# A change to a kernel

A Trainium2 kernel in raw Bass. Each change is traced through the code before it is run; then its result is given, and at the end why.

## The inputs

From the reference program:

~~~python
D_MODEL = 1024
BATCH = 1
SEQ = 512
DEPTH = 2
DEC_BATCH = 8
DEC_SEQ = 8
PAST_LEN = 256
PAGE_SIZE = 128
HEAD_DIM = 64
CONV_K = 4
RMS_EPS = 1e-6
MLP_HIDDEN = 4 * D_MODEL
QUERY_BLOCK = 128
N_AB = (DEPTH + 1) // 2
N_CD = DEPTH // 2
SSM_HEADS = D_MODEL // 64
SSM_HEAD_DIM = 64
SSM_INNER = SSM_HEADS * SSM_HEAD_DIM
SSM_GROUPS = 2
SSM_STATE = 128
SSM_CONV_DIM = SSM_INNER + 2 * SSM_GROUPS * SSM_STATE
SSM_CHUNK = 128
NSA_HEADS = D_MODEL // 64
NSA_KV_HEADS = 2
NSA_REP = NSA_HEADS // NSA_KV_HEADS
NSA_BLOCK = 64
NSA_TOPK = 16
NSA_WINDOW = 512
NSA_CMP_HIDDEN = 256
GDN_HEADS = D_MODEL // 128
GDN_HEAD_DIM = 128
GDN_WIDTH = GDN_HEADS * GDN_HEAD_DIM
GDN_CHUNK = 64
DIL_PATTERNS = ((128, 1), (512, 4), (2048, 16))
DIL_GROUPS = len(DIL_PATTERNS)
DIL_HEADS_PER_GROUP = 8
AB_IN = SSM_INNER + SSM_CONV_DIM + SSM_HEADS + NSA_HEADS * HEAD_DIM + 6 * NSA_KV_HEADS * HEAD_DIM + 3 * NSA_HEADS
AB_MIX = SSM_INNER + NSA_HEADS * HEAD_DIM
NEG = -1e30
~~~

The reference program's inputs, by name, type and shape:

~~~text
x_prompt: float32 [1, 512, 1024]
x_sample: float32 [8, 8, 1024]
cache_ssm_conv: float32 [1, 8, 3, 1536]
state_ssm: float32 [1, 8, 16, 64, 128]
cache_nsa_kv: float32 [1, 20, 128, 4, 2, 64]
cache_nsa_win_kv: float32 [1, 8, 256, 2, 2, 64]
cache_gdn_conv: float32 [1, 8, 3, 3072]
state_gdn: float32 [1, 8, 8, 128, 128]
cache_dil0_kv: float32 [1, 8, 128, 2, 8, 64]
cache_dil1_kv: float32 [1, 8, 256, 2, 8, 64]
cache_dil2_kv: float32 [1, 8, 256, 2, 8, 64]
page_table: int32 [8, 2]
norm_mix_pre: float32 [2, 1024]
norm_mix_post: float32 [2, 1024]
norm_mlp_pre: float32 [2, 1024]
norm_mlp_post: float32 [2, 1024]
mlp_w1: float32 [2, 1024, 4096]
mlp_w2: float32 [2, 4096, 1024]
ab_w_in: float32 [1, 1024, 4416]
ab_w_out: float32 [1, 2048, 1024]
ssm_conv_w: float32 [1, 4, 1536]
ssm_conv_b: float32 [1, 1536]
ssm_dt_bias: float32 [1, 16]
ssm_a_log: float32 [1, 16]
ssm_d: float32 [1, 16]
ssm_norm_w: float32 [1, 1024]
nsa_pe_k: float32 [1, 64, 64]
nsa_pe_v: float32 [1, 64, 64]
nsa_ck_w1: float32 [1, 4096, 256]
nsa_ck_w2: float32 [1, 256, 64]
nsa_cv_w1: float32 [1, 4096, 256]
nsa_cv_w2: float32 [1, 256, 64]
cd_w_in: float32 [1, 1024, 8720]
cd_w_out: float32 [1, 1536, 1024]
gdn_conv_w: float32 [1, 4, 3072]
gdn_dt_bias: float32 [1, 8]
gdn_a_log: float32 [1, 8]
gdn_norm_w: float32 [1, 128]
~~~

## The kernel

This version passes the check below. Parts that the changes do not touch are left out, as marked.

~~~python
from contextlib import ExitStack, contextmanager
import numpy as np
import concourse.bass as bass
from concourse import mybir
F32 = mybir.dt.float32
F32R = mybir.dt.float32r
I32 = mybir.dt.int32
ALU = mybir.AluOpType
ACT = mybir.ActivationFunctionType
AX = mybir.AxisListType
P = 128
D = 1024
KT = D // P
SEQ = 512
NB, NS = 8, 8
TS = NB * NS
NT = SEQ // P
# ... lines 18 to 24 left out
HD = 64
EPS = 1e-6
HID = 4 * D
NEG = -1e30
# ... lines 29 to 36 left out
DH = 8
DW = DH * HD
# ... lines 39 to 62 left out
def stage(nc, *names):
    at = nc.next_id()
    sems = [nc.alloc_semaphore(f"{name}_{at}") for name in names]
    with nc.Block(no_gpsimd_drain=True) as block:
        yield (block, *sems)
    nc.clear_and_free_semaphores(sems)
    nc.all_engine_barrier()
# ... lines 70 to 81 left out
    K.at = {}
# ... lines 83 to 145 left out
    K.chunks = plan
    K.end, K.split_at, K.split_chunks = [], [], []
    done = 0
    for n, (_, _, units, split, _) in enumerate(plan):
# ... lines 150 to 154 left out
    K.hi_sent = K.lo_sent = 0
# ... lines 156 to 159 left out
    K.high_slot, K.high_free, held = [], [], {}
    for i, n in enumerate(K.split_chunks):
        at = i % (HIGHS + 2) if n in wide else i % HIGHS
# ... lines 163 to 170 left out
    at = K.high_slot[i]
# ... lines 172 to 177 left out
        kt, cols, _, _, parts = K.chunks[n]
# ... lines 179 to 212 left out
    act.activation(ss, ss, ACT.Ln, scale=1.0 / n, bias=K.eps[0:ss.shape[0], :]).then_inc(link, 1)
    act.wait_ge(link, 1)
    return act.activation(ss, ss, ACT.Exp, scale=-0.5)
# ... lines 216 to 307 left out
            def _(pool):
                pool.memset(K.HT[:, :, TOK:TP], 0.0).then_inc(padded, 1)
                pool.wait_ge(padded, 1)
                pool.tensor_copy(K.HH[:, :, TOK:TP], K.HT[:, :, TOK:TP]).then_inc(padded, 1)
                pool.wait_ge(padded, 2)
                pool.tensor_copy(K.HTr[:, :, TOK:TP], K.HT[:, :, TOK:TP]).then_inc(padded, 1)
                split_low(K, pool, 0)
# ... lines 315 to 332 left out
        last = split_products(pe, K.PS[0:rows, 2 * pair, 0:n],
                              [((K.HH[:, k, x], K.HTr[:, k, x]), (wh[:, k, :], wl[:, k, :])) for k in range(KT)])
    return last
def project(nc, K, name, units, masks=None):
# ... lines 337 to 344 left out
        def _(sp):
            fill_ring(K, sp, units[-1][0] + RING)
        @block.gpsimd
        def _(pool):
            if masks:
                masks.draw(pool)
            split_low(K, pool, units[-1][0] + 1)
        @block.tensor
        def _(pe):
            for i, (chunk, mode, at, eng, _) in enumerate(units):
                if i == 0 or units[i - 1][0] != chunk:
                    W = split_wait(K, pe, chunk)
                if i >= 4:
                    e = units[i - 4][3]
                    pe.wait_ge(sem[e], done_by[e][i - 3])
                proj_matmuls(K, pe, W, mode, at, i % 4).then_inc(K.mm, 1)
        def evacuate(eng, name_):
            for i, (chunk, mode, at, e, evac) in enumerate(units):
                if name_ == "act" and (i == 0 or units[i - 1][0] != chunk):
                    split_high(K, eng, chunk + 1)
                if e == name_:
                    eng.wait_ge(K.mm, first + i + 1)
                    evac(eng, i % 4, at).then_inc(sem[e], 1)
        @block.scalar
        def _(act):
            evacuate(act, "act")
        @block.vector
        def _(dve):
            if masks:
                masks.build(K, dve)
            evacuate(dve, "dve")
# ... lines 376 to 396 left out
            def _(sp):
                XS = K.YT[:, 0:KT, :].rearrange("p k n -> p (k n)").rearrange("p (t d) -> p t d", t=TT)
                sp.dma_start(XS[:, 0:NT, :], K.x_prompt[0].rearrange("(t p) d -> p t d", p=P)).then_inc(K.x_in, 16)
                sp.dma_start(XS[0:TS, NT, :], K.x_sample.rearrange("b s d -> (b s) d")).then_inc(K.x_in, 16)
                fill_ring(K, sp, RING - 1)
            @block.scalar
            def _(act):
                for i, w in enumerate((K.norm_mix_pre[0], K.norm_mlp_pre[0], K.norm_mix_pre[1], K.norm_mlp_pre[1],
                                       K.norm_mix_post[0], K.norm_mlp_post[0], K.norm_mix_post[1], K.norm_mlp_post[1])):
                    act.dma_start(K.norm_rows[i * KT:(i + 1) * KT, :], w.rearrange("(k p) -> k p", p=P)).then_inc(K.small_in, 16)
                load_conv_rows(act, K, K.conv_rows, K.ssm_conv[0], K.ssm_conv_w[0], K.ssm_conv_b[0], [(0, 0, SCONV)], K.small_in)
                act.dma_start(K.table[:], K.page_table.rearrange("b n -> (b n)").unsqueeze(0)).then_inc(K.table_in, 16)
# ... lines 409 to 462 left out
        do = Chain(dve, self.link)
# ... lines 464 to 488 left out
        self.diff, self.xr, self.fi, self.pi, self.t1, self.t2, self.lo = (
            ctx.enter_context(nc.sbuf_tensor(f"l_{n}", [P, P], I32)) for n in ("diff", "xr", "fi", "pi", "t1", "t2", "lo"))
# ... lines 491 to 496 left out
        do = Chain(dve, self.link)
# ... lines 498 to 510 left out
        self.step, self.half = tmp("step", [P, 1]), tmp("half", [P, 1])
# ... lines 512 to 524 left out
        do = Chain(dve, self.link)
# ... lines 526 to 558 left out
    for to, at, n in cols:
# ... lines 560 to 565 left out
        last = pe.transpose(K.PS[:, bank, c * n:(c + 1) * n], rows[0:n, c * P:(c + 1) * P], K.ident[0:n, 0:n])
# ... lines 567 to 574 left out
    before = K.end[first - 1] if first else 0
# ... lines 576 to 579 left out
        def _(sp):
            fill_ring(K, sp, last_chunk + RING)
        @block.gpsimd
        def _(pool):
            for j in range(2):
                pool.memset(XC[:, j, 0:CONVK - 1], 0.0).then_inc(zeroed, 1)
            pool.memset(SX[:, :, TOK:TP], 0.0).then_inc(zeroed, 1)
            split_low(K, pool, last_chunk + 1)
        @block.tensor
        def _(pe):
            for u in range(n_ch):
                if u % 2 == 0:
                    W = split_wait(K, pe, first + u // 2)
                if u >= 4:
                    pe.wait_ge(raw_ready, 4 * (u - 3))
                proj_matmuls(K, pe, W, "T", u % 2, u % 4).then_inc(K.mm, 1)
# ... lines 596 to 650 left out
        last = pe.transpose(K.PS[0:27, 5 + c // 4, (c % 4) * P:(c % 4 + 1) * P], keep[:, c, :], K.ident[:])
    return last
def store_conv_state(K, sp, rows, out_p, out_s, cols):
    for to, at, n in cols:
# ... lines 655 to 660 left out
        last = split_products(pe, K.PS[0:n, bank + b, 0:HALF],
                              [((wh[:, k, :], wl[:, k, :]), (K.HH[:, k, half_of(b)], K.HTr[:, k, half_of(b)])) for k in range(KT)])
# ... lines 663 to 687 left out
        sm = [sb(f"s_sm{i}", [P, TT * SH]) for i in range(3)]
# ... lines 689 to 701 left out
                def _(sp):
                    fill_ring(K, sp, K.at["dt"] + RING)
                    sp.wait_ge(kept_out, 3)
                    store_conv_state(K, sp, rows, K.o_ssm_conv_p[0], K.o_ssm_conv_s[0], cols)
                    sp.wait_ge(K.state_out, 16 * K.n_state_out)
                @block.gpsimd
                def _(pool):
                    pool.memset(DTT[:, TOK:TP], 0.0).then_inc(padded, 1)
                    split_low(K, pool, K.at["dt"] + 1)
# ... lines 711 to 915 left out
    HP = SH // 2
# ... lines 917 to 1025 left out
        units = [(c, t) for c in range(4) for t in range(TT)]
        before = K.end[chunk - 1]
        with stage(nc, "z_silu", "z_used") as (block, z_silu, z_used):
            @block.sync
            def _(sp):
                fill_ring(K, sp, chunk + 3 + RING)
            @block.gpsimd
            def _(pool):
                masks.draw(pool)
                split_low(K, pool, chunk + 4)
            @block.tensor
            def _(pe):
                for i, (c, t) in enumerate(units):
                    if t == 0:
                        W = split_wait(K, pe, chunk + c)
                    if i >= 4:
                        pe.wait_ge(z_silu, i - 3)
                    proj_matmuls(K, pe, W, "N", t, i % 4).then_inc(K.mm, 1)
# ... lines 1044 to 1054 left out
            def _(dve):
                masks.build(K, dve)
                for i, (c, t) in enumerate(units):
                    n = TILES[t][1]
                    y = Y[0:n, t, c * QW:(c + 1) * QW]
                    dve.wait_ge(z_silu, i + 1)
                    dve.tensor_tensor(y, y, SZ[0:n, i % 2, :], ALU.mult).then_inc(z_used, 1)
# ... lines 1062 to 1069 left out
            def _(act):
                act.dma_start(nw[:], K.ssm_norm_w[0].rearrange("(k p) -> p k", p=P),
                              allow_slow_non_contiguous=True).then_inc(nw_in, 16)
                for t in range(TT):
                    if t:
                        act.wait_ge(sq_done, t)
                    act.activation(SQ[:], Y[:, t, :], ACT.Square, accum_out=ss[:, t:t + 1]).then_inc(sq_done, 1)
                inv_rms(act, K, ss[:], D, sq_done, TT, rs_link).then_inc(rs_done, 1)
# ... lines 1078 to 1100 left out
SCALE = HD ** -0.5
# ... lines 1102 to 1127 left out
        units = []
# ... lines 1129 to 1288 left out
        S = sb("c_S", [P, NT, NH, NBLK])
        mx = sb("c_mx", [P, NT, NH])
        sm = sb("c_sm", [P, NT, NH])
# ... lines 1292 to 1309 left out
            def _(pool):
                split_low(K, pool, K.at["mix", 0] + 1)
            @block.scalar
            def _(act):
                split_high(K, act, K.at["mix", 0] + 1)
                act.wait_ge(s_ready, 1)
                act.activation(flat, flat, ACT.Exp, scale=SCALE).then_inc(exp_done, 1)
# ... lines 1317 to 1336 left out
def nsa_prompt(nc, K, QT, KV, KTT, VCZ, PCT, GT):
    units = [(m, i, j) for m in range(REP) for i in range(NT) for j in range(2)]
    N = len(units)
    with ExitStack() as ctx:
        def sb(name, shape):
            return ctx.enter_context(nc.sbuf_tensor(name, shape, F32))
        E = sb("p_E", [P, 3, 2, SEQ])
        PT = K.HT[:].rearrange("p k n -> p (k n)")[:, 0:2048].rearrange("p (a b t n) -> p a b t n", a=2, b=2, t=NT)
        mx = sb("p_mx", [P, 3, 2])
        sm = sb("p_sm", [P, 3, 2])
        with stage(nc, "s_mm", "nm_ready", "exp_done", "rg_ready", "p_even", "p_odd", "turned", "t_act", "t_dve", "pv_done",
# ... lines 1348 to 1350 left out
            def _(sp):
                sp.dma_start(K.o_nsa_win_s[0, :, 0:PAST - NS].rearrange("b r k g d -> b r (k g d)"),
                             K.nsa_win[0, :, NS:].rearrange("b r k g d -> b r (k g d)")).then_inc(K.kept, 16)
                for o, c, w in ((K.o_dil_s[0], K.dil[0], 128), (K.o_dil_s[1], K.dil[1], PAST),
                                (K.o_dil_s[2], K.dil[2], PAST)):
                    sp.dma_start(o[0, :, 0:w - NS].rearrange("b r k h d -> b r (k h d)"),
                                 c[0, :, NS:].rearrange("b r k h d -> b r (k h d)")).then_inc(K.kept, 16)
# ... lines 1358 to 1404 left out
            def _(act):
                def evacuate(u):
                    i = units[u][1]
                    act.wait_ge(turned, u + 1)
                    if u >= 2:
                        act.wait_ge(pv_done, u - 1)
                    act.copy(PT[:, u % 2, 0, 0:i + 1, :].rearrange("p k n -> p (k n)"), K.PS[:, 4, 0:(i + 1) * P]).then_inc(t_act, 1)
                for u in range(N):
# ... lines 1413 to 1419 left out
                    for g in range(2):
                        act.activation(E[:, u % 3, g, 0:L], K.PS[:, 2 * (u % 2) + g, 0:L], ACT.Exp, scale=SCALE,
                                       bias=mx[:, u % 3, g:g + 1], accum_out=sm[:, u % 3, g:g + 1]).then_inc(exp_done, 1)
# ... lines 1423 to 1425 left out
            def _(pool):
                for u in range(N):
                    L = (units[u][1] + 1) * P
                    pool.wait_ge(rg_ready, u + 1)
                    pool.tensor_scalar(E[:, u % 3, 0, 0:L], E[:, u % 3, 0, 0:L], sm[:, u % 3, 0:1], None,
                                       ALU.mult).then_inc(p_even, 1)
            @block.vector
            def _(dve):
                do = Chain(dve, dve_link)
                def front(u):
# ... lines 1436 to 1445 left out
                def back(u):
# ... lines 1447 to 1454 left out
                def evacuate(u):
                    i = units[u][1]
                    dve.wait_ge(turned, u + 1)
                    if u >= 2:
                        dve.wait_ge(pv_done, u - 1)
                    dve.tensor_copy(PT[:, u % 2, 1, 0:i + 1, :].rearrange("p k n -> p (k n)"), K.PS[:, 5, 0:(i + 1) * P]).then_inc(t_dve, 1)
                def y(m):
                    dve.wait_ge(pv_done, 2 * NT * (m + 1))
                    dve.tensor_copy(K.YT[:, 8 + m, 0:SEQ], K.PS[:, 6 + m % 2, :]).then_inc(y_out, 1)
# ... lines 1464 to 1473 left out
def nsa_sample(nc, K, QT, KV, KTT, KCT, VCS, GS):
    NK = PAST + TS
    with ExitStack() as ctx:
        def sb(name, shape):
            return ctx.enter_context(nc.sbuf_tensor(name, shape, F32))
# ... lines 1479 to 1487 left out
        sm = sb("q_sm", [P, 3])
        with stage(nc, "old_in", "old_in_odd", "zeroed", "k_turned", "q_ready", "s_mm", "nm_ready", "exp_done", "p_ready", "turned",
# ... lines 1490 to 1493 left out
            def _(sp):
                for b in range(NB):
                    if b >= 2:
                        sp.wait_ge(pv_done, b - 1)
                    s = (old_in, old_in_odd)[b % 2]
                    sp.dma_start(old[:, b % 2, 0], K.past[b, :, 256:512].rearrange("(n p) c -> p n c", p=P)).then_inc(s, 16)
                    sp.dma_start(old[:, b % 2, 1], K.nsa_win[0, b].rearrange("(n p) k g d -> p n (k g d)", p=P)).then_inc(s, 16)
            @block.gpsimd
            def _(pool):
                pool.memset(Qz[:], 0.0).then_inc(zeroed, 1)
# ... lines 1504 to 1547 left out
            def _(act):
                for b in range(NB):
# ... lines 1550 to 1552 left out
                    for j in range(2):
                        act.activation(E[:, j, :], K.PS[:, 1 + j, 0:NK], ACT.Exp, scale=SCALE, bias=mx[:, j:j + 1],
                                       accum_out=sm[:, j:j + 1]).then_inc(exp_done, 1)
                    act.activation(Ec[:], K.PS[:, 1, NK:NK + SBLK], ACT.Exp, scale=SCALE, bias=mx[:, 2:3],
                                   accum_out=sm[:, 2:3]).then_inc(exp_done, 1)
            @block.vector
            def _(dve):
                do = Chain(dve, dve_link)
                dve.wait_ge(zeroed, 1)
                def keys(b):
# ... lines 1563 to 1602 left out
        self.M, self.post, self.pre, self.bank = M, post, pre, bank
# ... lines 1604 to 1616 left out
    act.activation(rs, rs, ACT.Ln, scale=1.0 / D, bias=K.eps[:]).then_inc(C.link, 1)
    act.wait_ge(C.link, n)
    act.activation(rs, rs, ACT.Exp, scale=-0.5).then_inc(C.rs, 1)
def chain_x(K, dve, C, b, ks, n=None):
# ... lines 1621 to 1663 left out
def half_product(K, pe, out, wh, wl, c, b, C=None):
# ... lines 1665 to 1673 left out
def layer_tail(nc, K, layer, parts):
# ... lines 1675 to 1678 left out
    before = K.end[mix - 1]
    pieces = [(o, None) for o in range(6)] + [(o, b) for b in range(2) for o in (6, 7)]
# ... lines 1681 to 1688 left out
    with ExitStack() as ctx:
        def sb(name, shape, dt=F32):
            return ctx.enter_context(nc.sbuf_tensor(f"lt{layer}_{name}", shape, dt))
# ... lines 1692 to 1694 left out
        K.WX = sb("WX", [P, 2, KT * CW], F32R)
        AH, ACC = high_low("AH", [P, NA, TOK])
        SQ1 = sb("SQ1", [P, 2, 2, HALF])
        K.SS1, K.SS2 = sb("SS1", [P, 2, HALF]), sb("SS2", [P, 2, HALF])
        K.SQ2 = sb("SQ2", [P, 4, HALF])
# ... lines 1700 to 2072 left out
def gdn(nc, K):
    with ExitStack() as ctx:
        def sb(name, shape):
            return ctx.enter_context(nc.sbuf_tensor(name, shape, F32))
# ... lines 2077 to 2095 left out
def gdn_scalars(nc, K, chunk, C, HW):
    U = TT * GH
    with ExitStack() as ctx:
        def sb(name, shape):
            return ctx.enter_context(nc.sbuf_tensor(name, shape, F32))
        sm = [sb(f"h_sm{i}", [P, U]) for i in range(3)]
# ... lines 2102 to 2112 left out
            def _(sp):
                fill_ring(K, sp, chunk + RING)
                sp.wait_ge(K.x_in, 48)
                for p in range(2):
                    load_conv_rows(sp, K, rows[p], K.gdn_conv[0], K.gdn_conv_w[0], None, gdn_cols(p), conv_in)
            @block.gpsimd
            def _(pool):
                pool.memset(BAT[:, TOK:TP], 0.0).then_inc(padded, 1)
                masks.draw(pool)
                split_low(K, pool, chunk + 1)
# ... lines 2123 to 2180 left out
def norm_over_partitions(nc, K, tiles, high, scale, apply, conv=None):
    N = len(tiles)
    RS = high[:, 0:N * TOK].rearrange("p (s n) -> p s n", s=N)
    with stage(nc, "squared", "summed", "logged", "rs_ready", "used", "kept_turned", "kept_out") as (
# ... lines 2185 to 2188 left out
            def _(sp):
                sp.wait_ge(kept_out, 3)
                store_conv_state(K, sp, rows, K.o_gdn_conv_p[0], K.o_gdn_conv_s[0], cols)
# ... lines 2192 to 2203 left out
        def _(act):
            for b in range(0, N, 4):
# ... lines 2206 to 2209 left out
                act.activation(RS[:, b:b + 4, SEQ:TOK], K.PS[:, 4, 0:4 * TS].rearrange("p (s n) -> p s n", s=4), ACT.Ln,
                               scale=scale, bias=K.eps[:]).then_inc(logged, 1)
# ... lines 2212 to 2215 left out
        def _(dve):
            if conv:
                dve.wait_ge(kept_turned, 1)
                for i in range(3):
                    dve.tensor_copy(rows[0:27, 512 * i:512 * (i + 1)], K.PS[0:27, 5 + i, :]).then_inc(kept_out, 1)
            for i in range(N):
                dve.wait_ge(rs_ready, i // 2 + 1)
                apply(dve, i, RS[:, i, :]).then_inc(used, 1)
def gdn_l2norm(nc, K, SX, high, n, n_q, conv):
    tiles = [SX[:, i, 0:TOK] for i in range(n)]
# ... lines 2226 to 2228 left out
    tiles = [SX[:, i, 0:TOK] for i in range(n)]
# ... lines 2230 to 2238 left out
def gdn_pair(nc, K, C, SX, high, heads, h_base):
    with ExitStack() as ctx:
        def sb(name, shape):
            return ctx.enter_context(nc.sbuf_tensor(f"{name}_{h_base + heads[0]}", shape, F32))
# ... lines 2243 to 2278 left out
        at = [{s: i + 1 for i, s in enumerate(steps)} for steps in (pe_steps, act_steps, dve_steps, pool_steps)]
        PE, AC, DV, PO = at
        with stage(nc, "pe_0", "pe_1", "act_0", "act_1", "dve_0", "dve_1", "pool_0", "pool_1", "s0_in", "dve_link") as (
# ... lines 2282 to 2349 left out
            def _(dve):
# ... lines 2351 to 2398 left out
                for a, b in enumerate(B):
                    dve.wait_ge(pes[a], PE["ss"])
                    dve.tensor_tensor(b.S0, b.S0, K.PSF[:, 2048 * a:2048 * a + NB * P].rearrange("p (b n) -> p b n", b=NB),
                                      ALU.add).then_inc(dves[a], 1)
            @block.tensor
            def _(pe):
# ... lines 2405 to 2411 left out
                def turn(out, src):
                    for t in range(TT):
                        last = pe.transpose(tile_(out, t), tile_(src, t), K.ident[:])
                    return last
# ... lines 2416 to 2426 left out
                for a, b in enumerate(B):
                    pe.wait_ge(dves[a], DV["LT"])
                    turn(b.A, b.k).then_inc(pes[a], 1)
                    pe.wait_ge(dves[a], DV["QKD"])
                    turn(b.Bp, b.v).then_inc(pes[a], 1)
                for a, b in enumerate(B):
                    pe.wait_ge(dves[a], DV["tok"])
                    turn(b.A, b.TT).then_inc(pes[a], 1)
# ... lines 2435 to 2479 left out
                for a, b in enumerate(B):
                    pe.wait_ge(acts[a], AC["VT"])
                    pe.transpose(K.PS[0:TS, b.bank + 3, P:2 * P], b.TM[:, SEQ:TOK], K.ident[:]).then_inc(pes[a], 1)
# ... lines 2483 to 2496 left out
DG = 3
DIL_W = (128, 512, 2048)
OLD = P + PAST + PAST // 2
NEW = DG * TS
def dilated(nc, K):
    HP = DH // 2
    with ExitStack() as ctx:
        def sb(name, shape):
            return ctx.enter_context(nc.sbuf_tensor(name, shape, F32))
        K.MS = sb("MS", [P, OLD])
        K.HM = sb("HM", [P, 2])
        q_tiles = [K.XT[:, i, 0:TOK] for i in range(2 * HP)] + [K.YT[:, 12 + i, 0:TOK] for i in range(HP)]
# ... lines 2509 to 2516 left out
        KD = sb("d_K", [P, DG * HP, TOK])
        V = sb("d_V", [P, TT, DG * DW])
        spare = sb("d_spare", [P, 2048])
        KST = spare[:, 0:2 * DW].rearrange("p (s n) -> p s n", s=2)
        dilated_keys(nc, K, chunk + 2 * DG, KD, KST)
        def v_out(c):
# ... lines 2523 to 2530 left out
def dilated_keys(nc, K, chunk, KD, KST):
    units = [(c, t) for c in range(2 * DG) for t in range(TT)]
    before = K.end[chunk - 1]
    KS = KST.rearrange("p s (e n) -> p (s e) n", e=2)
    with stage(nc, "k_rows", "turned", "k_copied") as (block, k_rows, turned, k_copied):
# ... lines 2536 to 2557 left out
        def _(pool):
            split_low(K, pool, chunk + 2 * DG)
        @block.tensor
        def _(pe):
            def turn(i):
                n = TILES[units[i][1]][1]
                pe.wait_ge(k_rows, i + 1)
                if i >= 2:
                    pe.wait_ge(k_copied, i - 1)
                for h in range(2):
                    last = pe.transpose(K.PS[:, 6 + i % 2, h * P:h * P + n], KS[0:n, i % 4, h * P:(h + 1) * P], K.ident[0:n, 0:n])
                last.then_inc(turned, 1)
            for i, (c, t) in enumerate(units):
# ... lines 2571 to 2574 left out
                proj_matmuls(K, pe, W, "N", t, i % 3).then_inc(K.mm, 1)
                if i:
                    turn(i - 1)
            turn(len(units) - 1)
        @block.scalar
        def _(act):
            sent = [0] * 4
            for i, (c, t) in enumerate(units):
                if t == 0:
                    split_high(K, act, chunk + c + 1)
                n = TILES[t][1]
                act.wait_ge(K.mm, before + i + 1)
                if i >= 4:
                    act.wait_ge(turned, i - 3)
                    act.wait_ge(K.keys_out[i % 4], 16 * sent[i % 4])
                act.copy(KS[0:n, i % 4, :], K.PS[0:n, 2 * (i % 3), 0:QW]).then_inc(k_rows, 1)
                sent[i % 4] += len(stores[i])
        @block.vector
        def _(dve):
            for i, (c, t) in enumerate(units):
                n = TILES[t][1]
                dve.wait_ge(turned, i + 1)
# ... lines 2597 to 2621 stand in the diff
                    w, cc = min(DIL_W[c], SEQ), slice(c * DW, (c + 1) * DW)
                    t0 = (SEQ - w) // P
                    sp.dma_start(K.o_dil_p[c][0, 0, :, 1].rearrange("(t p) h d -> p t (h d)", p=P), V[:, t0:NT, cc])\
                      .then_inc(K.state_out, 16)
                    w = min(DIL_W[c], PAST)
                    for b in range(NB):
                        sp.dma_start(K.o_dil_s[c][0, b, w - NS:, 1].rearrange("s h d -> s (h d)"),
# ... lines 2629 to 2742 stand in the diff
def old_keys(K, V, b):
    return old_rows(K, V, b)[:, 0:4 * DW].rearrange("p (n c) -> p n c", n=4)
def old_values(K, V, b):
    return old_rows(K, V, b)[:, 4 * DW:8 * DW].rearrange("p (n c) -> p n c", n=4)
def load_old(K, sp, out, b, kv, sem):
    sp.dma_start(out[:, 0, :], K.dil[0][0, b, :, kv].rearrange("p h d -> p (h d)")).then_inc(sem, 16)
    sp.dma_start(out[:, 1:3, :], K.dil[1][0, b, :, kv].rearrange("(n p) h d -> p n (h d)", p=P)).then_inc(sem, 16)
    sp.dma_start(out[:, 3, :], K.dil[2][0, b, :, kv].rearrange("(j t) h d -> j t (h d)", t=16)[:, 0:NS, :]).then_inc(sem, 16)
def dilated_sample(nc, K, q_tiles, KD, V, spare):
    HP = DH // 2
    GH2 = DG * HP
    E = V[:, 0:NT, :].rearrange("p t c -> p (t c)")[:, 8 * DW:8 * DW + 2 * (OLD + NEW)].rearrange("p (s n) -> p s n", s=2)
    Qz = spare[:, 0:64 * GH2].rearrange("p (s g r) -> p s g r", s=2, r=32)
    PT = spare[:, 64 * GH2:64 * GH2 + OLD].rearrange("p (n r) -> p n r", n=4)
    o = 64 * GH2 + OLD
    PTn = spare[0:TS, o:o + DG * P].rearrange("p (g r) -> p g r", g=DG)
    O = spare[:, o + DG * P:o + DG * P + P]
    old_at = ((0, 0, P), (1, P, P + PAST), (2, P + PAST, OLD))
    with ExitStack() as ctx:
        mx = ctx.enter_context(nc.sbuf_tensor("v_mx", [P, 2], F32))
        sm = ctx.enter_context(nc.sbuf_tensor("v_sm", [P, 2], F32))
        with stage(nc, "k_turned", "k_copied", "q_ready", "s_mm", "nm_ready", "exp_done", "p_ready", "turned", "t_copied", "tn_copied",
                   "pv_done", "o_out", "o_turned", "y_out", "dve_link") as (
                block, k_turned, k_copied, q_ready, s_mm, nm_ready, exp_done, p_ready, turned, t_copied, tn_copied,
# ... lines 2767 to 2772 stand in the diff
                            sp.wait_ge(k_turned, 4 * (b - 2))
                        load_old(K, sp, old_keys(K, V, b), b, 0, K.old_keys[b % 3])
                    if b >= 2:
                        if b >= 4:
                            sp.wait_ge(pv_done, b - 3)
                        load_old(K, sp, old_values(K, V, b - 1), b - 1, 1, K.old_values[(b - 1) % 3])
            @block.tensor
            def _(pe):
                def turn_keys(b, ns):
                    if ns[0] == 0:
                        pe.wait_ge(K.old_keys[b % 3], 48 * (b // 3 + 1))
                    for n in ns:
                        i = 4 * b + n
                        if i >= 2:
                            pe.wait_ge(k_copied, i - 1)
                        for h in range(HP):
                            last = pe.transpose(K.PS[:, i % 2, h * P:(h + 1) * P], old_keys(K, V, b)[:, n, h * P:(h + 1) * P], K.ident[:])
                        last.then_inc(k_turned, 1)
                def scores(b):
                    pe.wait_ge(q_ready, b + 1)
                    pe.wait_ge(k_copied, 4 * (b + 1))
                    if b:
                        pe.wait_ge(nm_ready, b)
                    for g, a, e in old_at:
                        for h in range(HP):
                            pe.matmul(K.PS[32 * h:32 * h + 32, 2, a:e], Qz[:, b % 2, HP * g + h, :], KD[:, HP * (b % 3) + h, a:e],
                                      start=True, stop=True)
                    for g in range(DG):
                        for h in range(HP):
                            last = pe.matmul(K.PS[32 * h:32 * h + 32, 3, g * TS:(g + 1) * TS], Qz[:, b % 2, HP * g + h, :],
                                             KD[:, HP * g + h, SEQ:TOK], start=True, stop=True)
                    last.then_inc(s_mm, 1)
                def turn(b):
                    pe.wait_ge(p_ready, b + 1)
# ... lines 2807 to 2815 left out
                def values(b):
                    pe.wait_ge(K.old_values[b % 3], 48 * (b // 3 + 1))
# ... lines 2818 to 2830 left out
                    last.then_inc(pv_done, 1)
                def turn_out(b):
                    pe.wait_ge(o_out, b + 1)
                    if b:
                        pe.wait_ge(y_out, b)
                    pe.transpose(K.PS[:, 7, 0:P], O, K.ident[:]).then_inc(o_turned, 1)
# ... lines 2837 to 2850 left out
            def _(act):
                for s in range(NB + 1):
                    if s < NB:
                        for n in range(4):
                            i = 4 * s + n
                            act.wait_ge(k_turned, i + 1)
                            if s >= 3:
                                act.wait_ge(s_mm, s - 2)
                            act.copy(KD[:, HP * (s % 3):HP * (s % 3 + 1), n * P:(n + 1) * P],
                                     K.PS[:, i % 2, :].rearrange("p (h c) -> p h c", h=HP)).then_inc(k_copied, 1)
                    if s >= 1:
                        act.wait_ge(turned, 2 * s - 1)
                        if s >= 2:
                            act.wait_ge(pv_done, s - 1)
                        act.copy(PT.rearrange("p n r -> p (n r)"), K.PS[:, 4, :]).then_inc(t_copied, 1)
                    if s < NB:
                        act.wait_ge(nm_ready, s + 1)
                        act.activation(E[:, s % 2, :], E[:, s % 2, :], ACT.Exp, scale=SCALE, bias=mx[:, s % 2:s % 2 + 1],
                                       accum_out=sm[:, s % 2:s % 2 + 1]).then_inc(exp_done, 1)
            @block.vector
            def _(dve):
# ... lines 2872 to 2879 left out
                def front(b):
                    dve.wait_ge(s_mm, b + 1)
# ... lines 2882 to 2889 left out
                    dve.tensor_scalar(mx[:, b % 2:b % 2 + 1], mx[:, b % 2:b % 2 + 1], -SCALE, None, ALU.mult).then_inc(nm_ready, 1)
                def back(b):
                    dve.wait_ge(exp_done, b + 1)
                    do(dve.reciprocal(sm[:, b % 2:b % 2 + 1], sm[:, b % 2:b % 2 + 1]))
                    dve.tensor_scalar(E[:, b % 2, :], E[:, b % 2, :], sm[:, b % 2:b % 2 + 1], None, ALU.mult).then_inc(p_ready, 1)
                def new_weights(b):
                    dve.wait_ge(turned, 2 * (b + 1))
                    if b:
                        dve.wait_ge(pv_done, b)
                    dve.tensor_copy(PTn.rearrange("p g r -> p (g r)"), K.PS[0:TS, 5, 0:DG * P]).then_inc(tn_copied, 1)
                def rows_out(b):
                    dve.wait_ge(pv_done, b + 1)
# ... lines 2902 to 2904 left out
                def y(b):
# ... lines 2906 to 2911 left out
                    last.then_inc(y_out, 1)
# ... lines 2913 to 2927 left out
def build(nc, K, upto=99):
    with ExitStack() as ctx:
        def sb(name, shape, dt=F32):
            return ctx.enter_context(nc.sbuf_tensor(name, shape, dt))
        def sem(name):
            return ctx.enter_context(nc.semaphore(name))
        K.n_phys = K.nsa_kv.shape[1]
        K.PS = ctx.enter_context(nc.psum_tensor("PS", [P, 8, 512], F32))
        K.PSF = K.PS[:].rearrange("p b n -> p (b n)")
# ... lines 2937 to 2939 left out
        K.X = sb("X", [P, KT * TP])
        K.XT = K.X[:].rearrange("p (k n) -> p k n", k=KT)
        K.HF, K.HH = sb2("HH", [P, KT, TP])
        K.HT, K.HTr = sb2("HT", [P, KT, TP])
        K.YT, K.YTr = sb2("YT", [P, 16, TP])
        K.WR, K.WRr = sb2("WR", [P, RING, KT * CW])
        K.WH = sb("WH", [P, HIGHS, KT * CW], F32R)
        K.eps = sb("eps", [P, 1])
        K.normT = sb("normT", [P, 8, KT])
        K.ident, K.ones, K.B8, K.CM = (sb(n, [P, P]) for n in ("ident", "ones", "B8", "CM"))
        UN = sb("UN", [P, 2 * TT * P])
        K.U5, K.NM5 = (UN[:, i * TT * P:(i + 1) * TT * P].rearrange("p (t n) -> p t n", t=TT) for i in range(2))
        K.MJ = UN[:]
        K.CV, K.CN = sb("CV", [P, NT, NBLK]), sb("CN", [P, NT, NBLK])
        K.R8, K.SELH = sb("R8", [8, P]), sb("SELH", [P, NH])
        K.SELC, K.SELT = sb("SELC", [P, NB, TS]), sb("SELT", [P, NB])
        K.MO = sb("MO", [P, 3, 15, NS])
        K.w_landed = [sem(f"w_landed{i}") for i in range(RING)]
        K.x_in, K.small_in, K.past_in, K.kept, K.state_out, K.weights_in = (
            sem(n) for n in ("x_in", "small_in", "past_in", "kept", "state_out", "weights_in"))
        K.n_weights_in = 0
        K.mm, K.hi, K.lo = (sem(n) for n in ("mm", "hi", "lo"))
        K.keys_out = [sem(f"keys_out{i}") for i in range(4)]
        K.old_keys, K.old_values = ([sem(f"old_{n}{i}") for i in range(3)] for n in ("keys", "values"))
        K.n_state_out, K.n_keys_out = 0, [0] * 4
        K.issued = 0
        plan_chunks(K)
        K.x_mid = nc.dram_tensor("x_mid", (P, KT, TOK), F32).ap()
        K.table = sb("table", [1, NB * PAGES], I32)
        K.table_in = sem("table_in")
        YTF = K.YT[:].rearrange("p k n -> p (k n)")
        K.conv_rows, K.norm_rows = YTF[:, KT * TP:KT * TP + SCONV], YTF[0:8 * KT, KT * TP + SCONV:KT * TP + SCONV + P]
# ... lines 2972 to 2985 left out
            def _(sp):
                sp.wait_ge(K.kept, 64)
                sp.wait_ge(K.past_in, 16 * NB * PAGES)
                sp.wait_ge(K.state_out, 16 * K.n_state_out)
                for i in range(4):
                    sp.wait_ge(K.keys_out[i], 16 * K.n_keys_out[i])
                for n in range(K.issued - RING, K.issued):
                    sp.wait_ge(K.w_landed[n % RING], landed(K, n))
# ... lines 2994 to 3019 left out
    K = Ctx()
# ... lines 3021 to 3024 left out
     K.gdn_dt_bias, K.gdn_a_log, K.gdn_norm_w) = (i[n] for n in _INS)
    K.dil = (d0, d1, d2)
# ... lines 3027 to 3029 left out
    K.o_dil_p, K.o_dil_s = (p0, p1, p2), (s0, s1, s2)
    K.past = nc.dram_tensor("past_rows", (NB, PAST, 4 * 2 * HD), F32).ap()
    K.gate_rows = nc.dram_tensor("gate_rows", (TS, 3 * NH), F32).ap()
# ... lines 3033 to 3035 left out
~~~

## The check

Each version is built for the chip and then run in the instruction-level simulator with its race detector on. The run must end, and the outputs must be finite and agree with the reference within bounds. A version can fail by a data race, a semaphore race, a deadlock, NaN or inf, wrong values, a read of memory that it has not written, or a refusal by the build. The simulator fills memory that was never written with NaN and refuses most reads of bytes that still belong to an earlier tile.

## Change 1, to the kernel above

~~~diff
--- before.py
+++ after.py
@@ -2597,25 +2597,23 @@
                 dve.tensor_copy(KD[:, 2 * c:2 * c + 2, t * P:t * P + n],
                                 K.PS[:, 6 + i % 2, 0:QW].rearrange("p (h n) -> p h n", h=2)[:, :, 0:n]).then_inc(k_copied, 1)
 def dilated_prompt_heads(nc, K, q_tiles, KD, V, spare):
-    units = [(h, i) for h in range(DH) for i in range(NT)]
+    HP = DH // 2
+    units = [(hp, i) for hp in range(HP) for i in range(NT)]
     N = len(units)
     work = K.HT[:].rearrange("p k n -> p (k n)")
-    SE = (work[:, 0:1280], work[:, 1280:2560], spare)
-    PT = work[:, 2560:5120].rearrange("p (s n) -> p s n", s=2)
+    SE = [ap.rearrange("p (e n) -> p e n", e=2) for ap in (work[:, 0:2560], work[:, 2560:5120],
+                                                          K.HF[:].rearrange("p k n -> p (k n)")[:, 4 * DW:4 * DW + 2560])]
+    PT = spare[:, 0:2048].rearrange("p (s e n c) -> p s e n c", s=4, e=2, n=2)
+    MJ2 = K.MJ[:, 256:].rearrange("p (g n) -> p g n", g=2)
     with ExitStack() as ctx:
-        nm = ctx.enter_context(nc.sbuf_tensor("f_nm", [P, 3], F32))
-        sm = ctx.enter_context(nc.sbuf_tensor("f_sm", [P, 3], F32))
-        def pieces(i):
-            lo = max(0, i - 1) * P
-            out = [(0, P if i == 0 else 0, lo, (i + 1) * P)]
-            for g in (1, 2):
-                out.append((g, 256 + 512 * (g - 1) + (NT - 1 - i) * P, 0, (i + 1) * P))
-            return out
+        nm = ctx.enter_context(nc.sbuf_tensor("f_nm", [P, 3, 2], F32))
+        sm = ctx.enter_context(nc.sbuf_tensor("f_sm", [P, 3, 2], F32))
         def keys(i):
-            return [(g, k) for g, _, a, b in pieces(i) for k in range(a // P, b // P)]
-        with stage(nc, "s_mm", "s_read", "nm_ready", "exp_done", "r_ready", "p_ready", "turned", "t_act", "t_dve",
-                   "pv_done", "y_out", "v_out", "dve_link") as (block, s_mm, s_read, nm_ready, exp_done, r_ready, p_ready,
-                                                               turned, t_act, t_dve, pv_done, y_out, v_out, dve_link):
+            return [(g, k) for g in (1, 2) for k in range(i + 1)] + [(0, k) for k in range(max(0, i - 1), i + 1)]
+        turns = [(u, keys(i)[c:c + 2], c) for u, (_, i) in enumerate(units) for c in range(0, len(keys(i)), 2)]
+        first_turn = [next(t for t, (v, _, _) in enumerate(turns) if v == u) for u in range(N)] + [len(turns)]
+        with stage(nc, "s_mm", "nm_ready", "exp_done", "p_ready", "turned", "t_out", "pv_done", "y_out",
+                   "dve_link") as (block, s_mm, nm_ready, exp_done, p_ready, turned, t_out, pv_done, y_out, dve_link):
             @block.sync
             def _(sp):
                 for c in range(DG):
@@ -2629,114 +2627,112 @@
                                      V[b * NS:(b + 1) * NS, NT, cc]).then_inc(K.state_out, 16)
                 K.n_state_out += DG * (1 + NB)
                 load_old(K, sp, old_keys(K, V, 0), 0, 0, K.old_keys[0])
-                load_old(K, sp, old_values(K, V, 0), 0, 1, K.old_values[0])
                 sp.wait_ge(K.state_out, 16 * K.n_state_out)
             @block.tensor
             def _(pe):
                 def scores(u):
-                    h, i = units[u]
-                    r = slice((h % 2) * HD, (h % 2 + 1) * HD)
+                    hp, i = units[u]
+                    lo, hi = max(0, i - 1) * P, (i + 1) * P
                     if u:
-                        pe.wait_ge(s_read, u)
-                    for g, _, a, b in pieces(i):
-                        last = pe.matmul(K.PS[:, g, 0:b - a], q_tiles[4 * g + h // 2][r, i * P:(i + 1) * P],
-                                         KD[r, 4 * g + h // 2, a:b], start=True, stop=True)
+                        pe.wait_ge(nm_ready, 2 * u)
+                    for g, e, out in ((1, 0, K.PS[:, 0, 0:hi]), (1, 1, K.PS[:, 2, 0:hi]), (0, 0, K.PS[:, 4, 0:hi - lo]),
+                                      (2, 0, K.PS[:, 1, 0:hi]), (2, 1, K.PS[:, 3, 0:hi]), (0, 1, K.PS[:, 4, 256:256 + hi - lo])):
+                        r = slice(e * HD, (e + 1) * HD)
+                        last = pe.matmul(out, q_tiles[4 * g + hp][r, i * P:(i + 1) * P], KD[r, 4 * g + hp, (lo if g == 0 else 0):hi],
+                                         start=True, stop=True)
                     last.then_inc(s_mm, 1)
-                def turn(u):
-                    n = len(keys(units[u][1]))
-                    pe.wait_ge(p_ready, u + 1)
-                    if u:
-                        pe.wait_ge(t_act, u)
-                        pe.wait_ge(t_dve, u)
-                    for k in range(n):
-                        last = pe.transpose(K.PSF[:, 1536 + k * P:1536 + (k + 1) * P], SE[u % 3][:, k * P:(k + 1) * P], K.ident[:])
+                def turn(t):
+                    u, ks, c = turns[t]
+                    if c == 0:
+                        pe.wait_ge(p_ready, 2 * (u + 1))
+                    if t >= 2:
+                        pe.wait_ge(t_out, t - 1)
+                    for e in range(2):
+                        for n in range(len(ks)):
+                            o = (2 * e + n) * P
+                            last = pe.transpose(K.PS[:, 5 + t % 2, o:o + P], SE[u % 3][:, e, (c + n) * P:(c + n + 1) * P], K.ident[:])
                     last.then_inc(turned, 1)
-                def values(u):
-                    h, i = units[u]
-                    out = K.PS[(h % 2) * HD:(h % 2 + 1) * HD, 6 + h % 2, i * P:(i + 1) * P]
-                    if i == 0 and h >= 2:
-                        pe.wait_ge(y_out, h - 1)
-                    pe.wait_ge(t_act, u + 1)
-                    pe.wait_ge(t_dve, u + 1)
-                    ks = keys(i)
+                def values(t):
+                    u, ks, c = turns[t]
+                    hp, i = units[u]
+                    if i == 0 and c == 0 and hp:
+                        pe.wait_ge(y_out, hp)
+                    pe.wait_ge(t_out, t + 1)
                     for n, (g, k) in enumerate(ks):
-                        last = pe.matmul(out, V[:, k, g * DW + h * HD:g * DW + (h + 1) * HD], PT[:, u % 2, n * P:(n + 1) * P],
-                                         start=(n == 0), stop=(n == len(ks) - 1))
+                        for e in range(2):
+                            v = g * DW + (2 * hp + e) * HD
+                            last = pe.matmul(K.PS[e * HD:(e + 1) * HD, 7, i * P:(i + 1) * P], V[:, k, v:v + HD],
+                                             PT[:, t % 4, e, n, :], start=(c + n == 0), stop=(c + n == len(keys(i)) - 1),
+                                             skip_group_check=True)
                     last.then_inc(pv_done, 1)
-                for s in range(N + 3):
+                for s in range(N + 2):
                     if s < N:
                         scores(s)
-                    if 2 <= s < N + 2:
-                        turn(s - 2)
-                    if s >= 3:
-                        values(s - 3)
+                    if s >= 2:
+                        for t in range(first_turn[s - 2], first_turn[s - 1]):
+                            turn(t)
+                            if t:
+                                values(t - 1)
+                values(len(turns) - 1)
             @block.scalar
             def _(act):
-                def evacuate(u):
-                    n = len(keys(units[u][1]))
-                    m = min(n, 4) * P
-                    act.wait_ge(turned, u + 1)
-                    if u >= 2:
-                        act.wait_ge(pv_done, u - 1)
-                    act.copy(PT[:, u % 2, 0:m], K.PSF[:, 1536:1536 + m]).then_inc(t_act, 1)
-                for u in range(N):
-                    if u >= 3:
-                        evacuate(u - 3)
+                def exponential(u, e):
                     n = len(keys(units[u][1])) * P
-                    act.wait_ge(nm_ready, u + 1)
-                    act.activation(SE[u % 3][:, 0:n], SE[u % 3][:, 0:n], ACT.Exp, scale=SCALE, bias=nm[:, u % 3:u % 3 + 1],
-                                   accum_out=sm[:, u % 3:u % 3 + 1]).then_inc(exp_done, 1)
-                for u in range(N - 3, N):
-                    evacuate(u)
-            @block.gpsimd
-            def _(pool):
-                for u in range(N):
-                    n = len(keys(units[u][1])) * P
-                    pool.wait_ge(r_ready, u + 1)
-                    pool.tensor_scalar(SE[u % 3][:, 0:n], SE[u % 3][:, 0:n], sm[:, u % 3:u % 3 + 1], None,
-                                       ALU.mult).then_inc(p_ready, 1)
+                    act.wait_ge(nm_ready, 2 * u + e + 1)
+                    act.activation(SE[u % 3][:, e, 0:n], SE[u % 3][:, e, 0:n], ACT.Exp, scale=-1.0, bias=nm[:, u % 3, e:e + 1],
+                                   accum_out=sm[:, u % 3, e:e + 1]).then_inc(exp_done, 1)
+                def evacuate(t):
+                    m = len(turns[t][1])
+                    act.wait_ge(turned, t + 1)
+                    if t >= 4:
+                        act.wait_ge(pv_done, t - 3)
+                    act.copy(PT[:, t % 4, :, 0:m, :], K.PS[:, 5 + t % 2, :].rearrange("p (e n c) -> p e n c", e=2, n=2)[:, :, 0:m, :])\
+                       .then_inc(t_out, 1)
+                for s in range(N + 2):
+                    ladder = range(first_turn[s - 2], first_turn[s - 1]) if s >= 2 else range(0)
+                    half = len(ladder) // 2
+                    for t in ladder[:half]:
+                        evacuate(t)
+                    if s < N:
+                        exponential(s, 0)
+                    for t in ladder[half:]:
+                        evacuate(t)
+                    if s < N:
+                        exponential(s, 1)
             @block.vector
             def _(dve):
                 do = Chain(dve, dve_link)
-                def front(u):
-                    h, i = units[u]
-                    dve.wait_ge(s_mm, u + 1)
-                    if u >= 3:
-                        dve.wait_ge(turned, u - 2)
-                    o = 0
-                    for g, m, a, b in pieces(i):
-                        last = dve.tensor_tensor(SE[u % 3][:, o:o + b - a], K.PS[:, g, 0:b - a], K.MJ[:, m:m + b - a], ALU.add)
-                        o += b - a
-                    last.then_inc(s_read, 1)
-                    dve.wait_ge(s_read, u + 1)
-                    do(dve.tensor_reduce(nm[:, u % 3:u % 3 + 1], SE[u % 3][:, 0:o], AX.X, ALU.max))
-                    dve.tensor_scalar(nm[:, u % 3:u % 3 + 1], nm[:, u % 3:u % 3 + 1], -SCALE, None, ALU.mult).then_inc(nm_ready, 1)
-                def back(u):
-                    dve.wait_ge(exp_done, u + 1)
-                    dve.reciprocal(sm[:, u % 3:u % 3 + 1], sm[:, u % 3:u % 3 + 1]).then_inc(r_ready, 1)
-                def evacuate(u):
+                def front(u, e):
+                    i = units[u][1]
+                    lo, hi = max(0, i - 1) * P, (i + 1) * P
+                    if e == 0:
+                        dve.wait_ge(s_mm, u + 1)
+                        if u >= 3:
+                            dve.wait_ge(turned, first_turn[u - 2])
+                    m = nm[:, u % 3, e:e + 1]
+                    do(dve.tensor_tensor_reduce(SE[u % 3][:, e, 0:2 * hi].rearrange("p (g n) -> p g n", g=2), K.PS[:, 2 * e:2 * e + 2, 0:hi],
+                                                MJ2[:, :, SEQ - hi:], -SCALE, -NEG, ALU.add, ALU.min, m))
+                    dve.tensor_tensor_reduce(SE[u % 3][:, e, 2 * hi:3 * hi - lo], K.PS[:, 4, 256 * e:256 * e + hi - lo],
+                                             K.MJ[:, (P if i == 0 else 0):(P if i == 0 else 0) + hi - lo], -SCALE, m, ALU.add, ALU.min, m)\
+                       .then_inc(nm_ready, 1)
+                def back(u, e):
                     n = len(keys(units[u][1])) * P
-                    dve.wait_ge(turned, u + 1)
-                    if u >= 2:
-                        dve.wait_ge(pv_done, u - 1)
-                    if n > 4 * P:
-                        dve.tensor_copy(PT[:, u % 2, 4 * P:n], K.PSF[:, 1536 + 4 * P:1536 + n]).then_inc(t_dve, 1)
-                    else:
-                        dve.engine_nop().then_inc(t_dve, 1)
-                def y(h):
-                    r = slice((h % 2) * HD, (h % 2 + 1) * HD)
-                    dve.wait_ge(pv_done, (h + 1) * NT)
-                    dve.tensor_copy(K.YT[r, 8 + h // 2, 0:SEQ], K.PS[r, 6 + h % 2, :]).then_inc(y_out, 1)
-                for s in range(N + 3):
-                    if s >= 3:
-                        evacuate(s - 3)
+                    dve.wait_ge(exp_done, 2 * u + e + 1)
+                    do(dve.reciprocal(sm[:, u % 3, e:e + 1], sm[:, u % 3, e:e + 1]))
+                    dve.tensor_scalar(SE[u % 3][:, e, 0:n], SE[u % 3][:, e, 0:n], sm[:, u % 3, e:e + 1], None, ALU.mult).then_inc(p_ready, 1)
+                def y(hp):
+                    dve.wait_ge(pv_done, first_turn[NT * (hp + 1)])
+                    dve.tensor_copy(K.YT[:, 8 + hp, 0:SEQ], K.PS[:, 7, :]).then_inc(y_out, 1)
+                for s in range(N + 2):
+                    if 1 <= s <= N:
+                        back(s - 1, 0)
+                        back(s - 1, 1)
                     if s < N:
-                        front(s)
-                    if 1 <= s <= N:
-                        back(s - 1)
-                    if s >= 8 and (s - 8) % NT == 0:
-                        y((s - 8) // NT)
-                y(DH - 1)
+                        front(s, 0)
+                        front(s, 1)
+                    if s >= NT + 2 and (s - NT - 2) % NT == 0:
+                        y((s - NT - 2) // NT)
+                y(HP - 1)
 def old_rows(K, V, b):
     return (K.HF[:].rearrange("p k n -> p (k n)"), K.HT[:].rearrange("p k n -> p (k n)"),
             V[:, 0:NT, :].rearrange("p t c -> p (t c)"))[b % 3]
@@ -2767,6 +2763,7 @@
                 pv_done, o_out, o_turned, y_out, dve_link):
             @block.sync
             def _(sp):
+                load_old(K, sp, old_values(K, V, 0), 0, 1, K.old_values[0])
                 for b in range(1, NB + 1):
                     if b < NB:
                         if b >= 3:
~~~

### Trace

1. Hunks in order.
 - Function head: units become (head pair, query tile), N=16. SE gets two halves per slot and moves to HT 0:2560, HT 2560:5120 and HF 2048:4608. PT moves to `spare`, four slots. nm and sm become [P,3,2]. keys(i) is reordered, and `turns` and `first_turn` are new. s_read, r_ready, t_act, t_dve and v_out go; t_out is new.
 - sync: the load of old values 0 leaves this stage.
 - tensor: scores use banks 0-4, transposes 5-6, values 7.
 - scalar: two exponentials per unit, and all evacuations.
 - gpsimd block removed.
 - vector: tensor_tensor_reduce replaces add, reduce and scale; back normalises.
 - dilated_sample: the load of old values 0 now opens its sync block.

2. Sizes. UN is 2*TT*P = 1280 columns with TT = 5, so `K.MJ[:, 256:]` is 1024 and splits as 2x512. The removed `work[:, 2560:5120]` puts KT*TP at 5120 or more; HF has the same shape, so 4608 fits. PT is 4*2*2*128 = 2048, the width of `spare`. keys(i) has 3, 6, 8 and 10 blocks for i=0..3; ten blocks are 1280, exactly one SE half. Turns per unit are 2, 3, 4, 5: 14 per pair, 56 in all. nm and sm grow by 12 bytes a partition each.

3. Does SE[2] in HF meet the DMA still in flight there? `load_old(K, sp, old_keys(K, V, 0), ...)` fills HF 0:2048, since old_keys takes `[:, 0:4 * DW]`. SE[2] starts at `4 * DW` = 2048. The values load, which targets 2048:4096, now follows the stage barrier. In dilated_sample, `values(0)` still waits for 48 on old_values[0]; the next load on that semaphore is b=3's, behind `pv_done, b - 3` = 1. The move closes both sides.

4. `spare` held KST, read by key stores. The first writer of `spare` was DVE at u=2 and is now ACT at turn 0. The removed function had no keys_out wait, so whatever ordered those stores precedes this stage, and `nc.all_engine_barrier()` carries it to ACT as well. The exact lines (2523 to 2530, 2536 to 2557) are left out.

5. Mask and layout. i=0: hi=128, lo=0; scores put g1/g2 of e=0 in banks 0 and 1, of e=1 in banks 2 and 3, and g0 in bank 4 at 0 or 256. front reads `K.PS[:, 2 * e:2 * e + 2, 0:hi]`, so g1 then g2, matching keys order, then g0 at 2*hi. `MJ2[:, :, SEQ - hi:]` starts at 384, the old `(NT - 1 - i) * P`. For i=3 it starts at 0 with width 512. The g0 offset stays P only for i=0. i=3: lo=256, g0 width 256, so bank 4 holds 0:256 and 256:512 exactly.

6. Arithmetic. Out is -SCALE*(s+mask), folded by min from `-NEG` = 1e30; a masked entry is about 1.25e29, below the seed. The second call seeds from m and writes m. Then `scale=-1.0, bias=nm` gives exp(SALE*x) relative to the maximum, with SALE standing for SCALE: the largest exponent is 0 and masked terms are 0. The first call is wrapped in `do(...)`, so m is settled before its read as a scalar; Chain's body is left out. Each call has one PSUM and one SBUF tensor input, which the Trainium skill's PSUM page allows. That the builder accepts a tensor seed m rests on its signature, which the Trainium skill does not state.

7. PSUM rules in scores. All six matmuls have start=True and nothing accumulates, so the second start in bank 4 clears only bits. Could the two bank 4 writers, on row tiles 0 and 64, run together? The Trainium skill's PSUM page says different row tiles may not access one bank at once. Issue order is r0, r64, (0,0) r0, (2,0) r0, (2,1) r64, (0,1) r64. The TensorE page has matmuls start and end in program order; (2,0) needs the rows that (0,0) occupies, and (0,1) starts after (2,0) and (2,1). Two matmuls separate them, one of them on each row group; the two do not stream together.

8. values: both e write bank 7, at partitions 0:64 and 64:128, hence separate quadrants. `start=(c + n == 0)` clears the whole bank in those quadrants, but earlier i groups are complete by then, since turns of a unit run in sequence. Data stays. Column tiles may share a bank. Last turn of i=0 has one key, c=2: stop at 2+0 == 2. ACT copies `0:m` with m=1 and values reads only n=0, so the unwritten half is unread.

9. Slot reuse.
 - turn(t) waits t_out t-1: evacuate(t-2) has freed bank 5+t%2.
 - evacuate(t) waits pv_done t-3: values(t-4) has freed PT slot t%4.
 - front(u) waits turned first_turn[u-2]; for u=3 that is first_turn[1] = 2, both turns of unit 0, so SE[0] is free.
 - scores(u) waits nm_ready 2u: both halves of u-1 have been read from banks 0-4, replacing s_read.
 - sm for exp(u): back(u-3) finished before turns of u-3, which front(u) awaited. nm: back(u-3) awaited exp_done of that unit before front(u).

10. Removed Pool multiply: back now does reciprocal through `do`, then tensor_scalar with p_ready. turn waits `p_ready, 2 * (u + 1)`, both halves. exp_done values 2u+e+1 follow ACT's order (s,0), (s,1). Each counter has one incrementing engine.

11. Deadlock, first trips. s=0: PE scores(0); DVE front(0); ACT exponential(0,0), (0,1). s=1: PE scores(1) needs nm_ready 2; DVE back(0) needs exp_done 2, then front(1). s=2: PE scores(2) needs nm_ready 4, turn(0) needs p_ready 2, turn(1) nothing more, values(0) needs t_out 1; ACT evacuates 0, then exponential(2,0) on front(2), whose scores PE issued before the turns.

12. Does the hp boundary stall? s=6: PE scores(6), turn(14), values(13), giving pv_done 14 = first_turn[4]; turn(15), then values(14) waits y_out 1. DVE at s=6: back(5) (exp_done 12, from ACT's s=5, whose evacuations need nothing later than unit 3), front(6) (turned 14, from PE's s=5), then y(0) on pv_done 14. ACT's evacuations of 14 and 15 wait only earlier values. y_out arrives. Bank 7 is not rewritten before it.

13. Last trips. s=16: back(15); PE turns unit 14. s=17: turns of unit 15, the last waiting p_ready 32; then `values(len(turns) - 1)` brings pv_done to 56. y runs at s=6, 10, 14 for 0..2, and y(3) waits first_turn[16] = 56. ACT's final ladder needs no later exponential. The queues empty.

14. Head mapping: `v = g * DW + (2 * hp + e) * HD`, q_tiles[4g+hp] rows e*64, and y writes all rows of YT 8+hp; this equals the old h=2hp+e with row slice (h%2)*64. YT 8..11 is disjoint from queries at 12 and up.

15. Weighing. No step reached a fault. The riskiest new access is SE[2] over HF, closed by the values load moving into dilated_sample and by the 2048 start. The bank 4 row-tile pair is closed by the matmul order. What remains is builder acceptance of the tensor-seeded tensor_tensor_reduce and the unprinted Chain. The expected result is a pass.

Verdict before the run: it passes the check (chance of passing: 80 in 100).

### Result

The version failed with a data race.

~~~text
PsumBankConflict: PSUM bank conflict (core 0): PE WRITE(PS) and the earlier PE WRITE(PS) both use PSUM bank 4, partitions 0-31, and nothing orders them: the earlier instruction is PE instruction #12335 and engine PE is only synchronized with PE instructions through #12332. PSUM collision: two Tensor Engine matmuls from different row tiles (stationary operands at SBUF partitions 0 and 64, tiling mode 64x128) write the same PSUM bank quadrant (partitions 0-127 and 0-127) without ordering. The PE array runs different row tiles of one tiling mode concurrently; on trn2 this is NRT error 1004 (PSUM_COLLISION) at 4 or more fp32 columns per matmul and silently wrong sums at 1-2 columns.
Prior Instruction I-23160 :  PE Matmult out=[dt.float32@PS_set+2048:[[4096, 128], [1, 128]]] in=[dt.float32@d_K_set:[[6912, 64], [1, 128]], dt.float32@X_set:[[5120, 64], [1, 128]]] start_tensor_calc=True stop_tensor_calc=True tile_size=(64, 128) tile_position=(0, 0) 
Current Instruction I-23163 :  PE Matmult out=[dt.float32@PS_set+2304:[[4096, 128], [1, 128]]] in=[dt.float32@d_K_set+442368:[[6912, 64], [1, 128]], dt.float32@X_set+327680:[[5120, 64], [1, 128]]] start_tensor_calc=True stop_tensor_calc=True tile_size=(64, 128) tile_position=(64, 0)  update:S[s_mm_23121]++1
~~~

## Trying a fix

The message names two PE writes to PSUM bank 4. I-23160 writes at PS+2048, which is 4*512, from tile_position=(0, 0): the (0, 0) entry of `scores`. I-23163 writes at PS+2304, 256 columns on, from (64, 0): the (0, 1) entry. Both cover partitions 0-127. The earlier one is #12335, and PE is synchronized only through #12332. The change set this off by putting both g=0 products in `K.PS[:, 4, ...]`. Step 7 relied on issue order and the two matmuls between, but neither is synchronization between row tiles. Banks 0-3 are filled at i=3, 5-6 hold transposes and 7 holds values, so no bank is free. The repair must make PE wait for the first write's completion before the second. The other banks each receive one row tile.

~~~diff
--- before.py
+++ after.py
@@ -2613,6 +2613,6 @@
         turns = [(u, keys(i)[c:c + 2], c) for u, (_, i) in enumerate(units) for c in range(0, len(keys(i)), 2)]
         first_turn = [next(t for t, (v, _, _) in enumerate(turns) if v == u) for u in range(N)] + [len(turns)]
-        with stage(nc, "s_mm", "nm_ready", "exp_done", "p_ready", "turned", "t_out", "pv_done", "y_out",
-                   "dve_link") as (block, s_mm, nm_ready, exp_done, p_ready, turned, t_out, pv_done, y_out, dve_link):
+        with stage(nc, "s_mm", "near_mm", "nm_ready", "exp_done", "p_ready", "turned", "t_out", "pv_done", "y_out",
+                   "dve_link") as (block, s_mm, near_mm, nm_ready, exp_done, p_ready, turned, t_out, pv_done, y_out, dve_link):
             @block.sync
             def _(sp):
@@ -2639,6 +2639,10 @@
                                       (2, 0, K.PS[:, 1, 0:hi]), (2, 1, K.PS[:, 3, 0:hi]), (0, 1, K.PS[:, 4, 256:256 + hi - lo])):
                         r = slice(e * HD, (e + 1) * HD)
+                        if g == 0 and e == 1:
+                            pe.wait_ge(near_mm, u + 1)
                         last = pe.matmul(out, q_tiles[4 * g + hp][r, i * P:(i + 1) * P], KD[r, 4 * g + hp, (lo if g == 0 else 0):hi],
                                          start=True, stop=True)
+                        if g == 0 and e == 0:
+                            last.then_inc(near_mm, 1)
                     last.then_inc(s_mm, 1)
                 def turn(t):
~~~

Each unit's (0, 0) matmul raises `near_mm` once, and the (0, 1) matmul waits for u+1, so the bank 4 writes are ordered. The next unit's first write follows `s_mm`, DVE and `nm_ready`. The producer is issued before its wait, so no deadlock arises. The stage has ten semaphores against the original thirteen. The remaining risk is a fault hidden after this first unit, such as the seeded reduction's values or the left-out Chain. A pass is likely. Chance of passing: 86 in 100.

The patched version passed the check.

The pass confirms that a completion wait between the two bank 4 writes is enough for the check, and it bore out the seeded reductions' values; the patched version was not run on a chip. `near_mm` cures the fault. It gives up any overlap between the (0, 0) product and the (0, 1) product and keeps the rest of the change. No other printed place shows the same slip: `values` writes bank 7 from full-height operands.

## Why change 1 failed

The deciding rule is in the message and in the Trainium skill's PSUM page: software must order row tiles that share a bank. Before the change, `r` followed `h % 2`, each `g` had its own bank, and `s_read` separated units. On a chip that page gives error 1004 for such writes when they meet; whether these two would meet, with two matmuls between, was not tried on a chip.

The trace in hindsight. Step 7 found the exact pair and the exact rule, then closed it with "the two do not stream together". It took program order and the matmuls in between as completion of (0,0) before (0,1) writes. The TensorE page states that order, but also that row tiles run concurrently. The useful question was which wait stands between the two writes: the only one in `scores` is `pe.wait_ge(nm_ready, 2 * u)`, ahead of all six matmuls and absent at u=0.

Step 15 repeated the error by listing the pair as closed by matmul order. The two doubts that it kept, the tensor seed and Chain, brought no fault in the patched version's run.

The slot, semaphore and trip counts of steps 2, 5 and 9 to 12 recount correctly. In step 13, the wait for `p_ready` 32 stands at the first turn of unit 15, where `c == 0`, and not at its last turn; the conclusion that the queues empty is unaffected.

To carry over. When a change folds two heads at partitions 0 and 64 into one unit, list the PSUM bank and output partitions of every matmul by row tile. Writes from two row tiles of one tiling mode into one bank and the same 32-partition quadrant need a completion wait or an explicit drain between them; disjoint columns or matmuls issued in between do not count as one.
